# A change to a kernel

A Trainium2 kernel in raw Bass. Each change is traced through the code before it is run; then its result is given, and at the end why.

## The inputs

From the reference program:

~~~python
D_MODEL = 1024
BATCH = 1
SEQ = 256
DEPTH = 1
NSA_HEADS = 8
NSA_KV_GROUPS = 2
NSA_HPG = NSA_HEADS // NSA_KV_GROUPS
NSA_HEAD_DIM = 64
NSA_WIDTH = NSA_HEADS * NSA_HEAD_DIM
NSA_KV_WIDTH = NSA_KV_GROUPS * NSA_HEAD_DIM
CMP_BLK = 32
CMP_STRIDE = 16
CMP_HID = 256
SEL_BLK = 64
N_SEL = 16
WINDOW = 512
Q_BLK = 128
ROPE_THETA = 10000.0
GDN_HEADS = 4
GDN_HEAD_DIM = 128
GDN_WIDTH = GDN_HEADS * GDN_HEAD_DIM
CONV_K = 4
GDN_CHUNK = 64
MIX_WIDTH = NSA_WIDTH + GDN_WIDTH
IN_SPLITS = (NSA_WIDTH, 6 * NSA_KV_WIDTH, 3 * NSA_HEADS, 3 * GDN_WIDTH, GDN_WIDTH, GDN_HEADS, GDN_HEADS)
IN_COLS = NSA_WIDTH + 6 * NSA_KV_WIDTH + 3 * NSA_HEADS + 4 * GDN_WIDTH + 2 * GDN_HEADS
PEER_HEADS = 8
PEER_TOPK = 16
N_KEYS = 128
N_EXPERTS = N_KEYS * N_KEYS
PEER_DKEY = 256
PEER_TBLK = 128
NEG_INF = -1e30
FORCE = 1e4
kernel_name = 'hybrid_nsa_gdn_peer'
_drawn_inputs = setup_inputs
def setup_inputs(seed: int = 0) -> dict:
    key = jax.random.key(seed)
    ks = jax.random.split(key, 20)
    f32 = jnp.float32
    nrm = lambda k, shape, s: jax.random.normal(k, shape, f32) * s
    dt = jnp.exp(jax.random.uniform(ks[10], (DEPTH, GDN_HEADS), f32, math.log(1e-3), math.log(1e-1)))
    return {
        'x': nrm(ks[0], (BATCH, SEQ, D_MODEL), 1.0),
        'attn_norm': 1.0 + nrm(ks[1], (DEPTH, D_MODEL), 0.02),
        'w_in': nrm(ks[2], (DEPTH, D_MODEL, IN_COLS), D_MODEL ** -0.5),
        'nsa_q_gain': 1.0 + nrm(ks[3], (DEPTH, NSA_HEAD_DIM), 0.02),
        'nsa_k_gain': 1.0 + nrm(ks[4], (DEPTH, 3, NSA_HEAD_DIM), 0.02),
        'cmp_pos': nrm(ks[5], (DEPTH, 2, CMP_BLK, NSA_HEAD_DIM), 0.1),
        'cmp_w1': nrm(ks[6], (DEPTH, 2, CMP_BLK * NSA_HEAD_DIM, CMP_HID), (CMP_BLK * NSA_HEAD_DIM) ** -0.5),
        'cmp_w2': nrm(ks[7], (DEPTH, 2, CMP_HID, NSA_HEAD_DIM), CMP_HID ** -0.5),
        'gdn_conv': nrm(ks[8], (DEPTH, CONV_K, 3 * GDN_WIDTH), CONV_K ** -0.5),
        'gdn_a_log': jnp.log(jax.random.uniform(ks[9], (DEPTH, GDN_HEADS), f32, 1.0, 16.0)),
        'gdn_dt_bias': dt + jnp.log(-jnp.expm1(-dt)),
        'gdn_out_gain': 1.0 + nrm(ks[11], (DEPTH, GDN_HEAD_DIM), 0.02),
        'w_out': nrm(ks[12], (DEPTH, MIX_WIDTH, D_MODEL), MIX_WIDTH ** -0.5),
        'ffn_norm': 1.0 + nrm(ks[13], (DEPTH, D_MODEL), 0.02),
        'peer_w_query': nrm(ks[14], (DEPTH, D_MODEL, PEER_HEADS * PEER_DKEY), D_MODEL ** -0.5),
        'peer_subkeys': nrm(ks[15], (DEPTH, 2, N_KEYS, PEER_DKEY // 2), (PEER_DKEY // 2) ** -0.5),
        'peer_u': nrm(ks[16], (DEPTH, N_EXPERTS, D_MODEL), D_MODEL ** -0.5),
        'peer_v': nrm(ks[17], (DEPTH, N_EXPERTS, D_MODEL), 0.5),
    }
def setup_inputs(seed=0):
    import zlib
    import numpy as np
    out = dict(_drawn_inputs(seed))
    spreads = {}
    factors = {'nsa_q_gain': 4.114, 'nsa_k_gain': 4.711}
    for name, (base, spread) in spreads.items():
        noise = np.random.default_rng([zlib.crc32(name.encode()), seed]).standard_normal(out[name].shape)
        drawn = base * np.exp(spread * noise) if base else spread * noise
        out[name] = jnp.asarray(drawn.astype(out[name].dtype))
    for name, factor in factors.items():
        out[name] = (out[name] * factor).astype(out[name].dtype)
    return out
~~~

## The kernel

This version passes the check below. Parts that the changes do not touch are left out, as marked.

~~~python
import math
import numpy as np
import concourse.bass as bass
from concourse import mybir
from concourse.alu_op_type import AluOpType as ALU
from contextlib import ExitStack
F32 = mybir.dt.float32
F32R = mybir.dt.float32r
U32 = mybir.dt.uint32
ACT = mybir.ActivationFunctionType
AX = mybir.AxisListType
P = 128
D, S = 1024, 256
DC = D // P
NT = S // P
HEADS, GROUPS, DH = 8, 2, 64
CMP_BLK, CMP_STRIDE, CMP_HID = 32, 16, 256
NCMP = S // CMP_STRIDE - CMP_BLK // CMP_STRIDE + 1
NC16 = 16
THETA = 10000.0
GH, GD, CONV_K, CHUNK = 4, 128, 4, 64
GW = GH * GD
PH, TOPK, NKEYS = 8, 16, 128
NEG = -1e30
LOWEST = -3.0e38
EPS = 1e-6
SLOT = DC * 512
MISC = 2 * GROUPS * DH + 3 * HEADS + 2 * GH
LEVELS = 6
CONST = {}
def _layout(table, widths):
    at = 0
    for name, n in widths:
        table[name] = (at, at + n)
        at += n
    return at
NCONST = _layout(CONST, [("upper", P), ("nlower", P), ("strict", P), ("nm0", P), ("nm0t", P)]
# ... lines 38 to 40 left out
PARAM = {}
NPARAM = _layout(PARAM, [("gains", 12 * DH), ("kg0", DH), ("outg", GD), ("alog", GH), ("dtb", GH), ("attng", DC),
# ... lines 43 to 45 left out
    def put(name, a):
        lo, hi = CONST[name]
        c[:a.shape[0], lo:hi] = a.reshape(a.shape[0], -1)
# ... lines 49 to 70 left out
    def rope(pos):
        a = pos.astype(np.float32)[..., None] * inv
        return np.concatenate([np.cos(a)] * 2, -1), np.concatenate([-np.sin(a), np.sin(a)], -1)
# ... lines 74 to 82 left out
def keep_constants():
    c = np.zeros((P, 2 * P), np.float32)
    c[:, :P] = np.eye(P)
    c[:, P:] = np.arange(P)[None, :]
    return c
def units():
    out = [(0, br, h, 4) for br in range(2) for h in (0, 4)]
    return out + [(1, br, h, 2) for br in range(2) for h in range(0, 8, 2)]
UNITS = units()
def job_list():
    jobs = [("ssq",), ("misc", 0), ("misc", 1)]
    jobs += [("qkv", b) for b in range(6)]
    jobs += [("gcol",), ("gb", 0), ("gb", 1)]
    jobs += [("l2", b) for b in range(4)]
    jobs += [("qp", 0), ("qp", 1), ("kvp", 0), ("kvp", 1), ("zp", 0), ("zp", 1)]
    jobs += [("kk", 0), ("kk", 1), ("at", 0), ("at", 1), ("kq", 0), ("kq", 1)]
    jobs += [("ktok", 0), ("ktok", 1), ("vtok", 0), ("vtok", 1)]
    jobs += [("kvct", 0), ("kvct", 1), ("qt", 0), ("kt", 0), ("qt", 1), ("kt", 1)]
    gdn = []
    for l in range(1, LEVELS):
        gdn += [[("w", l, 0), ("w", l, 1)], [("pa", l, 0), ("pb", l, 0), ("pa", l, 1), ("pb", l, 1)]]
    gdn += [[("u", 0), ("wt", 0), ("u", 1), ("wt", 1)], [("kv", 0)]]
    for c in range(1, 4):
        gdn += [[("vn", c)], [("o1", c)] + ([("kv", c)] if c < 3 else [])]
        if c % 2:
            gdn[-1] += [("o2", c // 2)]
    nsa = [("h1", 0), ("h1", 1), ("c2k",), ("c2v",), ("s", 0), ("s", 1), ("kct",), ("sc", 0), ("sc", 1)]
    tail = []
    for u in range(len(UNITS) + 2):
        if u >= 2:
            tail.append(("o", u - 2))
        if u < len(UNITS):
            tail.append(("pt", u))
        if u + 2 < len(UNITS):
            tail.append(("s", u + 2))
        if u == 0:
            tail += [("pct", 0), ("pct", 1)]
        if u == 1:
            tail += [("oc", 0), ("oc", 1)]
    nsa += tail
    at = 0
    for i, g in enumerate(gdn):
        jobs += g
        until = len(nsa) * (i + 1) // len(gdn)
        jobs += nsa[at:until]
        at = until
    jobs += [("ot", T, hf) for T in range(NT) for hf in range(2)]
    jobs += [("y", T, hf) for T in range(NT) for hf in range(2)]
    jobs += [("xt", b) for b in range(4)]
    jobs += [("q", b) for b in range(8)]
    jobs += [("sk", T, b) for T in range(NT) for b in range(4)]
    return jobs
JOBS = job_list()
JOB = {j: n for n, j in enumerate(JOBS)}
BANKS = 8
TOPK_LINKS = 16
RSLOTS = 4
NBLK = NKEYS
Q = NBLK // 2 // RSLOTS
G_BANK, A_BANK = 4, 6
SLOTS = 4
LOADS = [("misc", 1), ("qkv", 1), ("qkv", 3), ("qkv", 5), ("qp", 1), ("kvp", 1), ("zp", 1), ("h1", 0), ("h1", 1),
         ("y", 1, 0), ("y", 1, 1), ("q", 1), ("q", 3), ("q", 5), ("q", 7)]
def build(nc, dram, out_d):
# ... lines 147 to 149 left out
    with ctx:
        def sem(name):
            return ctx.enter_context(nc.semaphore(name))
        def sb(name, cols, dt=F32, where=None, parts=P):
            return (where or ctx).enter_context(nc.sbuf_tensor(name, [parts, cols], dt))
        X = sb("X", NT * D)[:, :].rearrange("p (t d) -> p t d", t=NT)
        KEEP = sb("KEEP", 2 * P)
        IDENT, IOTA = KEEP[:, 0:P], KEEP[:, P:2 * P]
        FFNG = sb("FFNG", DC)[:, :]
        MHALF = sb("MHALF", 1)[:, :]
        SUBK = sb("SUBK", 2 * P)[:, :].rearrange("p (h n) -> p h n", h=2)
        PS = ctx.enter_context(nc.psum_tensor("PS", [P, BANKS, 512], F32))
        early = ExitStack()
        W = sb("W", SLOTS * SLOT, where=early)
        ONES = sb("ONES", P, where=early)
        F_COLS = 34000
        FB = sb("FB", F_COLS, where=early)
        top = [0]
        def take(n, at=None):
            lo = top[0] if at is None else at
            if at is None:
                top[0] += n
                assert top[0] <= F_COLS, top[0]
            return FB[:, lo:lo + n]
        early.close()
        C = take(NCONST)
        PR = take(NPARAM)
        def const(name):
            return C[:, CONST[name][0]:CONST[name][1]]
        def param(name):
            return PR[:, PARAM[name][0]:PARAM[name][1]]
        XT_AT = top[0]
        XT = take(DC * S).rearrange("p (c t) -> p c t", c=DC)
        HT = take(DC * S).rearrange("p (c t) -> p c t", c=DC)
        QP_AT = top[0]
        QPW = S + 4
        QP = take(12 * QPW).rearrange("p (b t) -> p b t", b=12)
        CV_AT = top[0]
        CV = take(12 * S).rearrange("p (b t) -> p b t", b=12)
        RN_AT = top[0]
        RN = take(8 * S).rearrange("p (b t) -> p b t", b=8)
        OC_AT = top[0]
        XR = take(NT * 8 * DH).rearrange("p (t h d) -> p t h d", t=NT, d=DH)
        KR = take(NT * 4 * 2 * DH).rearrange("p (t h r d) -> p t h r d", t=NT, r=2, d=DH)
        VSW = take(NT * 4 * DH).rearrange("p (t h d) -> p t h d", t=NT, d=DH)
        GAB = take(NT * 32).rearrange("p (t n) -> p t n", t=NT)
        SG = take(NT * 28).rearrange("p (t n) -> p t n", t=NT)
        Z = take(NT * GW).rearrange("p (t n) -> p t n", t=NT)
        def mat():
            return take(NT * GW).rearrange("p (t h n) -> p t h n", t=NT, h=GH)
        DL, DU, EG, AM, AT_, TI, TT, KBG, KD, VB = (mat() for _ in range(10))
        STATE = take(GW).rearrange("p (h n) -> p h n", h=GH)
        TMP = take(1024)
        TMP2 = take(512)
        KCBD = take(64).rearrange("p (g r n) -> p g r n", g=2, r=2)
        HK = take(64).rearrange("p (c n) -> p c n", c=2)
        HV = take(256).rearrange("p (c g m n) -> p c g m n", c=2, g=2, m=4)
        PC = [take(128) for _ in range(2)]
        KC, KC2, KC3 = take(64), take(128), take(64)
        SQ = take(8 * S, at=XT_AT).rearrange("p (b t) -> p b t", b=8)
        XN = X[:, :, 0:768].rearrange("p t (h d) -> p t h d", d=DH)
        KCV = take(NT * 4 * 2 * DH, at=RN_AT).rearrange("p (t h r d) -> p t h r d", t=NT, r=2, d=DH)
        X2 = take(4 * S, at=XT_AT).rearrange("p (k t) -> p k t", k=4)
        YB = take(2 * 16 * 32, at=XT_AT + 4 * S).rearrange("p (k m g n) -> p k m g n", k=2, m=16, g=2)
        KZ = take(4 * 2 * S, at=CV_AT).rearrange("p (b g r t) -> p b g r t", b=2, g=2, r=2)
        QT = take(NT * 512, at=CV_AT + 8 * S).rearrange("p (a t) -> p a t", a=4)
        CT = [take(NT * GW, at=RN_AT + i * NT * GW).rearrange("p (t h n) -> p t h n", t=NT, h=GH) for i in range(2)]
        SM = [take(512, at=QP_AT + 512 * i) for i in range(2)]
        PT = [take(512, at=QP_AT + 1024 + 512 * i).rearrange("p (b t) -> p b t", b=4) for i in range(3)]
        VBD = take(512, at=QP_AT + 2560).rearrange("p (h d) -> p h d", h=HEADS)
        OC = take(NT * D, at=OC_AT).rearrange("p (t d) -> p t d", t=NT)
        OT = take(DC * S, at=XT_AT + 2048).rearrange("p (c t) -> p c t", c=DC)
        XNORM = take(NT * D, at=RN_AT).rearrange("p (t d) -> p t d", t=NT)
        WW, U, WT, OG, QD = AM, DL, AM, TI, EG
        PCT = take(256)
        SMA = take(320)
        sm_at = [0]
        def small(n):
            lo = sm_at[0]
            sm_at[0] += n
            assert sm_at[0] <= 320
            return SMA[:, lo:lo + n]
# ... lines 232 to 250 left out
        EPSC = small(1)
        GATED = sb("GATED", NKEYS * S)
        H2H, H2L = sb("H2H", DC * S, F32R), sb("H2L", DC * S, F32R)
        TABH, TABL = sb("TABH", 2 * D, F32R), sb("TABL", 2 * D, F32R)
        RING = sb("RING", RSLOTS * D)
        CFH, CFL = sb("CFH", 2 * S, F32R), sb("CFL", 2 * S, F32R)
        H2T = sb("H2T", DC * S)
        ROUTE = sb("ROUTE", 3 * S)
        ROUTE_T = sb("ROUTE_T", 3 * S)
        TOK = sb("TOK", 3 * 16)[:, :].rearrange("p (c q) -> p c q", c=3)
        ONEHOT = sb("ONEHOT", 4 * (P + 64))[:, :].rearrange("p (q n) -> p q n", q=4)
        TOPT = 18432
        QRY = GATED[:, TOPT:TOPT + 16 * S].rearrange("p (b t) -> p b t", b=16)
        SCORES = GATED[:, TOPT + 16 * S:TOPT + 32 * S]
        kt_at = [TOPT + 32 * S]
        def ktake(n):
            kt_at[0] += n
            return GATED[:, kt_at[0] - n:kt_at[0]]
        KS = ktake(2 * NKEYS).rearrange("p (f n) -> p f n", f=2)
        KV_ = ktake(2 * TOPK).rearrange("p (f k) -> p f k", f=2)
        KI = ktake(2 * TOPK).bitcast(U32).rearrange("p (f k) -> p f k", f=2)
        KIF = ktake(2 * TOPK).rearrange("p (f k) -> p f k", f=2)
        CAND = ktake(TOPK * TOPK)
        POS = ktake(TOPK).bitcast(U32)
        POSF = ktake(2 * TOPK).rearrange("p (f k) -> p f k", f=2)
        POSU = ktake(2 * TOPK).bitcast(U32).rearrange("p (f k) -> p f k", f=2)
        EQ = ktake(2 * TOPK * TOPK).rearrange("p (f k a) -> p f k a", f=2, k=TOPK)
        RES = ktake(3 * TOPK).rearrange("p (c k) -> p c k", c=3)
        GSUM = ktake(2 * PH)[:, :]
        CARRIER = ktake(1)
# ... lines 281 to 292 left out
        tab_hi = sem("tab_hi")
# ... lines 294 to 296 left out
        coef_hi, coef_lo = sem("coef_hi"), sem("coef_lo")
        onehot_ready, gate_mm, gated = sem("onehot_ready"), sem("gate_mm"), sem("gated")
        route_exp_in, route_exp, route_ready, route_t = sem("route_exp_in"), sem("route_exp"), sem("route_ready"), sem("route_t")
        route_t_in, h2_ready, h2h_ready, h2l_ready = sem("route_t_in"), sem("h2_ready"), sem("h2h_ready"), sem("h2l_ready")
        topk_link, tok_ready = sem("topk_link"), sem("tok_ready")
        out_ready, out_done = sem("out_ready"), sem("out_done")
        def view(t, offset, *dims):
            a = t[:, 0:1]
            return bass.AP(a.tensor, offset, [list(a.ap[0])] + [list(d) for d in dims])
        def phases(eng, step, finish=None):
            for ph in range(4):
                step(ph, 0)
                with eng.Fori(1, Q - 1) as m:
                    step(ph, m)
                step(ph, Q - 1)
                if finish:
                    finish(ph)
        def wait(eng, semaphore, value):
            if not isinstance(value, int) or value > 0:
                eng.wait_ge(semaphore, value)
        def full(eng, *job):
            eng.wait_ge(ps_full, JOB[job] + 1)
        def evacuated(eng, *job):
            n = JOB[job]
            eng.wait_ge(ps_free[n % BANKS], n // BANKS + 1)
        def bank(*job):
            return PS[:, JOB[job] % BANKS, :]
        def release(ins, *job):
            ins.then_inc(ps_free[JOB[job] % BANKS], 1)
        def wslot(n):
            return W[:, (n % SLOTS) * SLOT:(n % SLOTS + 1) * SLOT]
        block = ctx.enter_context(nc.Block())
        @block.sync
        def _(sp):
            sp.dma_start(XT.rearrange("p c t -> p (c t)"), xt_d).then_inc(xt_in, 16)
            sp.dma_start(W[:, 0:DC * MISC], wmisc_d).then_inc(weights_in[0], 16)
            sp.dma_start(C, consts_d).then_inc(consts_in, 16)
            sp.dma_start(PR, params_d).then_inc(consts_in, 16)
            sp.dma_start(KEEP[:, :], keep_d).then_inc(consts_in, 16)
            for n in range(1, len(LOADS)):
                if n >= SLOTS:
                    full(sp, *LOADS[n - SLOTS])
                sp.dma_start(wslot(n), wslots_d[n - 1]).then_inc(weights_in[n % SLOTS], 16)
                if n == 6:
                    sp.dma_start(FFNG, ffng_d).then_inc(subk_in, 16)
                    sp.dma_start(SUBK.rearrange("p h n -> p (h n)"), subk_d).then_inc(subk_in, 16)
                if n == 9:
                    sp.wait_ge(s["xr_ready"], 4)
                    sp.dma_start(X.rearrange("p t d -> p (t d)"), x_d).then_inc(x_in, 16)
            def table(t_d, i, k):
                a = t_d[0]
                sp.dma_start(RING[:, k * D:(k + 1) * D], bass.AP(a.tensor, i * (P * D), [[D, P], [1, D]]))\
                    .then_inc(table_in[k], 16)
            def step(ph, m):
                for k in range(RSLOTS):
                    b = 4 * m + 4 * Q * ph + k
                    wait(sp, tab_lo_dve, b - RSLOTS + 1)
                    wait(sp, tab_lo_pool, b - RSLOTS + 1)
                    table(u_d if ph < 2 else v_d, b - (0 if ph < 2 else NBLK), k)
            sp.wait_ge(s["xn_ready"], NT)
            phases(sp, step)
            for t in range(NT):
                sp.wait_ge(out_ready, 2 * (t + 1))
                sp.dma_start(out_d[:, t * D:(t + 1) * D], X[:, t]).then_inc(out_done, 16)
            sp.wait_ge(out_done, 16 * NT)
        @block.gpsimd
        def _(pool):
            g = nc.gpsimd
            count = [0]
            def link(ins):
                count[0] += 1
                ins.then_inc(pool_link, 1)
                pool.wait_ge(pool_link, count[0])
            def power(out, in_, shape):
                e = MHALF[0:shape[0], :]
                for _ in range(len(shape) - 2):
                    e = e.unsqueeze(1)
                return g.tensor_tensor(out, in_, e.to_broadcast(shape), ALU.pow)
            link(g.memset(MHALF, -0.5))
            g.memset(QP[:, :, 0:CONV_K - 1], 0.0).then_inc(s["qp_zero"], 1)
            for T in range(NT):
                pool.wait_ge(s["dexp_done"], 2 * T + 2)
                g.tensor_tensor(DL[:, T], DL[:, T], const("strict").unsqueeze(1).to_broadcast([P, GH, P]), ALU.mult)\
                    .then_inc(s["dmask_done"], 1)
                g.tensor_tensor(DU[:, T], DU[:, T], const("upper").unsqueeze(1).to_broadcast([P, GH, P]), ALU.mult)\
                    .then_inc(s["dmask_done"], 1)
            for T in range(NT):
                pool.wait_ge(s["xq_mean"], T + 1)
                power(rs12[:, T], rs12[:, T], [P, 12]).then_inc(s["xq_rstd"], 1)
            pool.wait_ge(s["kqT_ready"], 8)
            pool.wait_ge(s["gls_ready"], 2 * NT)
            for T in range(NT):
                g.tensor_tensor(QD[:, T], EG[:, T], CV[:, 0:4, T * P:(T + 1) * P], ALU.mult).then_inc(s["qd_ready"], 1)
            for l in range(1, LEVELS):
                for T in range(NT):
                    evacuated(pool, "at", T)
                    if l >= 3:
                        full(pool, "w", l - 2, T)
                    if l == 2:
                        full(pool, "kvct", 1)
                    g.tensor_tensor(CT[l % 2][:, T], AT_[:, T],
                                    const(f"mt{l}").unsqueeze(1).to_broadcast([P, GH, P]), ALU.mult)\
                        .then_inc(s["ct_ready"], 1)
                if l == 2:
                    pool.wait_ge(s["kc_mean"], 1)
                    power(kcs[0:32, :], kcs[0:32, :], [32, 1]).then_inc(s["kc_rstd"], 1)
            for T in range(NT):
                pool.wait_ge(s["og_mean"], T + 1)
                power(gr[:, T], gr[:, T], [P, GH]).then_inc(s["og_rstd"], 1)
            for T in range(NT):
                pool.wait_ge(s["x1_mean"], T + 1)
                power(xs[:, T:T + 1], xs[:, T:T + 1], [P, 1]).then_inc(s["x1_rstd"], 1)
            def step(ph, m):
                for k in range(RSLOTS):
                    b = 4 * m + 4 * Q * ph + k
                    pool.wait_ge(tab_hi, 2 * b + 1)
                    lo = k % 2 * D + 512
                    g.tensor_tensor(TABL[:, lo:lo + 512], RING[:, k * D + 512:(k + 1) * D],
                                    TABH[:, lo:lo + 512].bitcast(F32), ALU.subtract).then_inc(tab_lo_pool, 1)
            phases(pool, step)
        @block.tensor
        def _(pe):
            mm = nc.tensor.matmul
            def begin(*job):
                n = JOB[job]
                if n >= BANKS:
                    pe.wait_ge(ps_free[n % BANKS], n // BANKS)
                return bank(*job)
            def end(ins):
                ins.then_inc(ps_full, 1)
            def weights(n):
                pe.wait_ge(weights_in[n % SLOTS], 16 * (n // SLOTS + 1))
                return wslot(n)
            def rows(job, b, lhs, w, lo, n):
                for c in range(DC):
                    last = mm(b[:, 0:n], lhs[:, c], w[:, c, lo:lo + n], start=c == 0, stop=c == DC - 1)
                end(last)
            def transposes(job, b, ins_, ident=IDENT):
                for i, a in enumerate(ins_):
                    last = nc.tensor.transpose(b[:, i * P:(i + 1) * P], a, ident)
                end(last)
            def run(job):
                kind, *a = job
                T = a[-1] if a else 0
# ... lines 441 to 658 left out
            def gates(ph, m, k):
                g = m + Q * (ph - 1)
                for idx in range(4 * k, 4 * k + 4):
                    if idx % 8 == 0:
                        wait(pe, gated, 2 * g - 1 + idx // 8)
                    pe.wait_ge(onehot_ready, 16 * g + idx + 1)
                    o = ONEHOT[:, idx % 4]
                    mm(PS[:, G_BANK + idx // 8, idx % 8 * 64:idx % 8 * 64 + 64], o[:, 0:P], o[:, P:P + 64],
                       start=True, stop=True).then_inc(gate_mm, 1)
            def step(ph, m):
                for k in range(RSLOTS):
                    b = 4 * m + 4 * Q * ph + k
                    if ph in (1, 2):
                        gates(ph, m, k)
                    pe.wait_ge(tab_lo_dve, b + 1)
                    pe.wait_ge(tab_lo_pool, b + 1)
                    hi, lo = (t[:, k % 2 * D:(k % 2 + 1) * D] for t in (TABH, TABL))
                    if ph < 2:
                        wait(pe, gelu_done, b - 1)
                        out = PS[:, A_BANK + k % 2, 0:S]
                        terms = [(hi, H2H), (hi, H2L), (lo, H2H)]
                        for n, (u, h) in enumerate(terms):
                            for c in range(DC):
                                last = mm(out, u[:, c * P:(c + 1) * P], h[:, c * S:(c + 1) * S],
                                          start=n == 0 and c == 0, stop=n == 2 and c == DC - 1)
                    else:
                        pe.wait_ge(coef_lo, b - NBLK + 1)
                        first = ph == 2 and isinstance(m, int) and m == 0 and k == 0
                        final = ph == 3 and isinstance(m, int) and m == Q - 1 and k == RSLOTS - 1
                        for t in range(NT):
                            chi, clo = (x[:, k % 2 * S + t * P:k % 2 * S + (t + 1) * P] for x in (CFH, CFL))
                            for n, (cf, tab) in enumerate(((chi, hi), (chi, lo), (clo, hi))):
                                for hf in range(2):
                                    last = mm(PS[:, 2 * t + hf, :], cf, tab[:, hf * 512:(hf + 1) * 512],
                                              start=first and n == 0, stop=final and n == 2)
                    last.then_inc(blocks_done, 1)
            def finish(ph):
                if ph == 0:
                    pe.wait_ge(route_ready, 1)
                    for c in range(3):
                        for t in range(NT):
                            i = c * NT + t
                            last = nc.tensor.transpose(PS[:, G_BANK + i // 4, i % 4 * P:(i % 4 + 1) * P],
                                                       ROUTE[:, i * P:(i + 1) * P], IDENT)
                    last.then_inc(route_t_in, 1)
# ... lines 704 to 706 left out
        def _(act):
            A = nc.scalar.activation
            def run(job):
                kind, *a = job
                T = a[-1] if a else 0
# ... lines 712 to 803 left out
                elif kind == "xt":
                    evacuated(act, *job)
                    cols = slice(2 * a[0] * S, (2 * a[0] + 2) * S)
                    A(H2H[:, cols], H2T[:, cols], ACT.Copy).then_inc(h2h_ready, 1)
                elif kind == "q":
                    full(act, *job)
# ... lines 810 to 815 left out
            for job in JOBS:
                run(job)
            def gelu(b, k):
                act.wait_ge(blocks_done, b + 1)
                A(view(GATED, b * S, (1, S)), PS[:, A_BANK + k % 2, 0:S], ACT.Gelu_apprx_tanh).then_inc(gelu_done, 1)
            def step(ph, m):
                for k in range(RSLOTS):
                    b = 4 * m + 4 * Q * ph + k
                    act.wait_ge(table_in[k], 16 * (m + Q * ph + 1))
                    wait(act, blocks_done, b - 1)
                    for hf in (1, 0):
                        A(TABH[:, k % 2 * D + hf * 512:k % 2 * D + hf * 512 + 512],
                          RING[:, k * D + hf * 512:k * D + hf * 512 + 512], ACT.Copy).then_inc(tab_hi, 1)
                    if ph < 2:
                        if not isinstance(b, int) or b > 0:
                            gelu(b - 1, k - 1)
                    else:
                        if isinstance(b, int) and b == NBLK:
                            gelu(b - 1, k - 1)
                        if k == 0:
                            act.wait_ge(gated, 2 * Q * (ph - 1))
                        A(CFH[:, k % 2 * S:(k % 2 + 1) * S], view(GATED, (b - NBLK) * S, (1, S)), ACT.Copy)\
                            .then_inc(coef_hi, 1)
            def finish(ph):
                if ph == 0:
                    act.wait_ge(route_exp_in, 1)
                    A(ROUTE[:, 2 * S:3 * S], ROUTE[:, 2 * S:3 * S], ACT.Exp).then_inc(route_exp, 1)
            phases(act, step, finish)
        @block.vector
        def _(dve):
            v = nc.vector
            count = [0]
            def link(ins):
                count[0] += 1
                ins.then_inc(dve_link, 1)
                dve.wait_ge(dve_link, count[0])
            def bc(a, axis, shape):
                return a.unsqueeze(axis).to_broadcast(shape)
            def heads(b, h):
                return b.rearrange("p (h n) -> p h n", h=h)
            def run(job):
                kind, *a = job
                T = a[-1] if a else 0
# ... lines 859 to 1109 left out
                elif kind == "o":
# ... lines 1111 to 1121 left out
                    o = OC[:, t, h0 * DH:(h0 + nh) * DH]
                    v.tensor_tensor(o, o, TMP[:, 0:nh * DH], ALU.add).then_inc(s["oc_nsa"], 1)
                elif kind == "y":
                    t, hf = a
# ... lines 1126 to 1130 left out
                    if hf == 1:
# ... lines 1132 to 1135 left out
                        dve.wait_ge(s["x1_rstd"], t + 1)
                        v.tensor_scalar(XNORM[:, t], X[:, t], xs[:, t:t + 1], None, ALU.mult).then_inc(s["xn_ready"], 1)
                elif kind == "xt":
                    full(dve, *job)
# ... lines 1140 to 1151 left out
            linked = [0]
            def topk(m, k):
                def after(ins, carry=False):
                    linked[0] += 1
                    ins.then_inc(topk_link, 1)
                    dve.wait_ge(topk_link, TOPK_LINKS * m + linked[0])
                    if carry:
                        v.memset(CARRIER, 0.0)
                if k == 0:
                    linked[0] = 0
                if k == 0:
                    after(v.tensor_copy(KS, view(GATED, TOPT + 16 * S + m * 2 * NKEYS, (NKEYS, 2), (1, NKEYS))), carry=True)
                    for f in range(2):
                        ins = v.max(KV_[:, f, 0:8], KS[:, f])
                    after(ins, carry=True)
                    for f in range(2):
                        v.max_index(KI[:, f, 0:8], KV_[:, f, 0:8], KS[:, f])
                    for f in range(2):
                        ins = v.match_replace(KS[:, f], KV_[:, f, 0:8], KS[:, f], LOWEST)
                    after(ins, carry=True)
                elif k == 1:
                    for f in range(2):
                        ins = v.max(KV_[:, f, 8:16], KS[:, f])
                    after(ins, carry=True)
                    for f in range(2):
                        ins = v.max_index(KI[:, f, 8:16], KV_[:, f, 8:16], KS[:, f])
                    after(ins)
                    v.tensor_copy(KIF, KI)
                    after(v.tensor_tensor(CAND.rearrange("p (a b) -> p a b", a=TOPK), bc(KV_[:, 0], 2, [P, TOPK, TOPK]),
                                         bc(KV_[:, 1], 1, [P, TOPK, TOPK]), ALU.add), carry=True)
                elif k == 2:
                    after(v.max(RES[:, 2, 0:8], CAND), carry=True)
                    v.max_index(POS[:, 0:8], RES[:, 2, 0:8], CAND)
                    after(v.match_replace(CAND, RES[:, 2, 0:8], CAND, LOWEST), carry=True)
                    after(v.max(RES[:, 2, 8:16], CAND), carry=True)
                    after(v.max_index(POS[:, 8:16], RES[:, 2, 8:16], CAND))
                    v.tensor_scalar(POSU[:, 0], POS, 4, None, ALU.logical_shift_right)
                    after(v.tensor_scalar(POSU[:, 1], POS, TOPK - 1, None, ALU.bitwise_and))
                    after(v.tensor_copy(POSF, POSU))
                else:
                    shape = [P, 2 * TOPK, TOPK]
                    eq = EQ.rearrange("p f k a -> p (f k) a")
                    after(v.tensor_tensor(eq, bc(IOTA[:, 0:TOPK], 1, shape), bc(POSF.rearrange("p f k -> p (f k)"), 2, shape),
                                         ALU.is_equal))
                    after(v.tensor_tensor(EQ, EQ, bc(KIF, 2, [P, 2, TOPK, TOPK]), ALU.mult))
                    after(v.tensor_reduce(RES[:, 0:2], EQ, AX.X, ALU.add))
                    after(v.tensor_copy(view(ROUTE, m * TOPK, (S, 3), (1, TOPK)), RES))
                    assert linked[0] == TOPK_LINKS
            def multiply(ph, m, bk):
                g = m + Q * (ph - 1)
                dve.wait_ge(gate_mm, 16 * g + 8 * bk + 8)
                o = view(GATED, (ph - 1) * 64 * S + m * 16 + 8 * bk, (S, 64), (1, 8))
                v.tensor_tensor(o, o, PS[:, G_BANK + bk, :].rearrange("p (t i) -> p i t", i=64), ALU.mult).then_inc(gated, 1)
            def onehots(ph, m, k):
                g = m + Q * (ph - 1)
                lo = (ph - 1) * 64
                for q in range(4):
                    idx = 4 * k + q
                    wait(dve, gate_mm, 16 * g + idx - 3)
                    o = ONEHOT[:, q]
                    v.tensor_scalar(o[:, 0:P], IOTA, TOK[:, 1, idx:idx + 1], None, ALU.is_equal)
                    v.tensor_scalar(o[:, P:P + 64], IOTA[:, lo:lo + 64], TOK[:, 0, idx:idx + 1], TOK[:, 2, idx:idx + 1],
                                    ALU.is_equal, ALU.mult).then_inc(onehot_ready, 1)
            def step(ph, m):
                for k in range(RSLOTS):
                    b = 4 * m + 4 * Q * ph + k
                    dve.wait_ge(tab_hi, 2 * b + 2)
                    v.tensor_tensor(TABL[:, k % 2 * D:k % 2 * D + 512], RING[:, k * D:k * D + 512],
                                    TABH[:, k % 2 * D:k % 2 * D + 512].bitcast(F32), ALU.subtract).then_inc(tab_lo_dve, 1)
                    if ph >= 2:
                        dve.wait_ge(coef_hi, b - NBLK + 1)
                        cols = slice(k % 2 * S, (k % 2 + 1) * S)
                        v.tensor_tensor(CFL[:, cols], view(GATED, (b - NBLK) * S, (1, S)), CFH[:, cols].bitcast(F32),
                                        ALU.subtract).then_inc(coef_lo, 1)
                    if ph == 0:
                        topk(m, k)
                    elif ph < 3:
                        if k == 0:
                            if not isinstance(m, int) or m > 0:
                                multiply(ph, m - 1, 1)
                            v.tensor_copy(TOK, view(ROUTE_T, m * 16, (S, 3), (1, 16))).then_inc(tok_ready, 1)
                            dve.wait_ge(tok_ready, m + Q * (ph - 1) + 1)
                        elif k == 2:
                            if isinstance(m, int) and m == 0:
                                dve.wait_ge(gelu_done, NBLK // 2 * ph)
                            multiply(ph, m, 0)
                        onehots(ph, m, k)
            def finish(ph):
                if ph in (1, 2):
                    multiply(ph, Q - 1, 1)
                if ph == 0:
                    gv = ROUTE[:, 2 * S:3 * S].rearrange("p (u k) -> p u k", k=TOPK)
                    shape = [P, 2 * PH, TOPK]
                    link(v.tensor_copy(GSUM, gv[:, :, 0]))
                    v.tensor_tensor(gv, gv, bc(GSUM, 2, shape), ALU.subtract).then_inc(route_exp_in, 1)
                    dve.wait_ge(route_exp, 1)
                    link(v.tensor_reduce(GSUM, gv, AX.X, ALU.add))
                    link(v.reciprocal(GSUM, GSUM))
                    v.tensor_tensor(gv, gv, bc(GSUM, 2, shape), ALU.mult).then_inc(route_ready, 1)
                    dve.wait_ge(route_t_in, 1)
                    v.tensor_copy(ROUTE_T[:, 0:512], PS[:, G_BANK, :])
                    link(v.tensor_copy(ROUTE_T[:, 512:768], PS[:, G_BANK + 1, 0:256]))
            phases(dve, step, finish)
            dve.wait_ge(blocks_done, 2 * NBLK)
            for t in range(NT):
                for hf in range(2):
                    xv = X[:, t, hf * 512:(hf + 1) * 512]
                    v.tensor_tensor(xv, xv, PS[:, 2 * t + hf, :], ALU.add).then_inc(out_ready, 1)
    return
def prepare(inputs):
# ... lines 1262 to 1265 left out
    def kvcols(n):
        return w_in[:, kv0 + n * 128:kv0 + (n + 1) * 128]
# ... lines 1268 to 1271 left out
    def rows(a):
        return np.ascontiguousarray(a.reshape(-1, P, a.shape[1]).transpose(1, 0, 2).reshape(P, -1))
# ... lines 1274 to 1281 left out
    def put(name, a):
        lo, hi = PARAM[name]
        par[:, lo:hi] = a
    kg = i["nsa_k_gain"][0]
    put("gains", np.concatenate([np.tile(i["nsa_q_gain"][0], 8), np.tile(kg[1], 2), np.tile(kg[2], 2)])[None])
# ... lines 1287 to 1302 left out
def kernel(**inputs):
    import concourse.bacc as bacc
    from concourse.bass_utils import run_bass_kernel_spmd
    arrays = prepare(inputs)
    nc = bacc.Bacc("TRN2", target_bir_lowering=False, num_devices=1)
    d = {n: nc.dram_tensor("in_" + n, a.shape, F32, kind="ExternalInput").ap() for n, a in arrays.items()}
    out = nc.dram_tensor("out", (P, NT * D), F32, kind="ExternalOutput").ap()
    build(nc, d, out)
    r = run_bass_kernel_spmd(nc, [{"in_" + n: a for n, a in arrays.items()}], core_ids=[0])
    y = r.results[0]["out"]
    return y.reshape(P, NT, D).transpose(1, 0, 2).reshape(1, S, D)
~~~

## The check

Each version is built for the chip and then run in the instruction-level simulator with its race detector on. The run must end, and the outputs must be finite and agree with the reference within bounds. A version can fail by a data race, a semaphore race, a deadlock, NaN or inf, wrong values, a read of memory that it has not written, or a refusal by the build. The simulator fills memory that was never written with NaN and refuses most reads of bytes that still belong to an earlier tile. The race detector takes semaphore waits and drains, with what follows from them, as order. Queue order serves between TensorE's matmuls and transposes, except in the row-tile case below; on another engine it does not order a compute instruction's write after an earlier compute instruction's read, whatever the distance. It also counts as data races, when nothing orders them, two engines on one PSUM bank and 32-partition quadrant, reads included; two matmuls from different row tiles of one tiling mode into one bank and quadrant; and two Pool instructions in which different Q7 cores both read or both write the same 16 partitions, the cores being counted from each operand's start partition. A wait on an engine's compute instruction covers its earlier compute instructions. Most reads of SBUF or PSUM bytes last written under another tensor's name are refused, padding included.

## Change 1, to the kernel above

~~~diff
--- before.py
+++ after.py
@@ -135,7 +135,8 @@
 JOBS = job_list()
 JOB = {j: n for n, j in enumerate(JOBS)}
 BANKS = 8
-TOPK_LINKS = 16
+TOPK_LINKS = 9
+OH_TOKENS = 8
 RSLOTS = 4
 NBLK = NKEYS
 Q = NBLK // 2 // RSLOTS
@@ -258,7 +259,8 @@
         ROUTE = sb("ROUTE", 3 * S)
         ROUTE_T = sb("ROUTE_T", 3 * S)
         TOK = sb("TOK", 3 * 16)[:, :].rearrange("p (c q) -> p c q", c=3)
-        ONEHOT = sb("ONEHOT", 4 * (P + 64))[:, :].rearrange("p (q n) -> p q n", q=4)
+        ONEHOT2 = H2T[:, 0:OH_TOKENS * P].rearrange("p (q n) -> p q n", q=OH_TOKENS)
+        ONEHOT1 = H2T[:, OH_TOKENS * P:OH_TOKENS * (P + 64)].rearrange("p (q n) -> p q n", q=OH_TOKENS)
         TOPT = 18432
         QRY = GATED[:, TOPT:TOPT + 16 * S].rearrange("p (b t) -> p b t", b=16)
         SCORES = GATED[:, TOPT + 16 * S:TOPT + 32 * S]
@@ -275,7 +277,7 @@
         POSF = ktake(2 * TOPK).rearrange("p (f k) -> p f k", f=2)
         POSU = ktake(2 * TOPK).bitcast(U32).rearrange("p (f k) -> p f k", f=2)
         EQ = ktake(2 * TOPK * TOPK).rearrange("p (f k a) -> p f k a", f=2, k=TOPK)
-        RES = ktake(3 * TOPK).rearrange("p (c k) -> p c k", c=3)
+        RES = ktake(TOPK)
         GSUM = ktake(2 * PH)[:, :]
         CARRIER = ktake(1)
         consts_in, xt_in, x_in, subk_in = sem("consts_in"), sem("xt_in"), sem("x_in"), sem("subk_in")
@@ -299,6 +301,8 @@
         route_exp_in, route_exp, route_ready, route_t = sem("route_exp_in"), sem("route_exp"), sem("route_ready"), sem("route_t")
         route_t_in, h2_ready, h2h_ready, h2l_ready = sem("route_t_in"), sem("h2_ready"), sem("h2h_ready"), sem("h2l_ready")
         topk_link, tok_ready = sem("topk_link"), sem("tok_ready")
+        keys_ready, cand_ready = sem("keys_ready"), sem("cand_ready")
+        places_ready, placed = sem("places_ready"), sem("placed")
         out_ready, out_done = sem("out_ready"), sem("out_done")
         def view(t, offset, *dims):
             a = t[:, 0:1]
@@ -409,11 +413,29 @@
             def step(ph, m):
                 for k in range(RSLOTS):
                     b = 4 * m + 4 * Q * ph + k
+                    if ph >= 2:
+                        pool.wait_ge(coef_hi, b - NBLK + 1)
+                        cols = slice(k % 2 * S, (k % 2 + 1) * S)
+                        g.tensor_tensor(CFL[:, cols], view(GATED, (b - NBLK) * S, (1, S)), CFH[:, cols].bitcast(F32),
+                                        ALU.subtract).then_inc(coef_lo, 1)
                     pool.wait_ge(tab_hi, 2 * b + 1)
                     lo = k % 2 * D + 512
                     g.tensor_tensor(TABL[:, lo:lo + 512], RING[:, k * D + 512:(k + 1) * D],
                                     TABH[:, lo:lo + 512].bitcast(F32), ALU.subtract).then_inc(tab_lo_pool, 1)
-            phases(pool, step)
+                    if ph == 0 and k == 1 and not (isinstance(m, int) and m == 0):
+                        place(m - 1)
+                    if ph == 0 and k == 2:
+                        pool.wait_ge(keys_ready, m + 1)
+                        shape = [P, TOPK, TOPK]
+                        g.tensor_tensor(CAND.rearrange("p (a b) -> p a b", a=TOPK), KV_[:, 0].unsqueeze(2).to_broadcast(shape),
+                                        KV_[:, 1].unsqueeze(1).to_broadcast(shape), ALU.add).then_inc(cand_ready, 1)
+            def place(m):
+                pool.wait_ge(places_ready, m + 1)
+                g.tensor_tensor(EQ, EQ, KIF.unsqueeze(2).to_broadcast([P, 2, TOPK, TOPK]), ALU.mult).then_inc(placed, 1)
+            def finish(ph):
+                if ph == 0:
+                    place(Q - 1)
+            phases(pool, step, finish)
         @block.tensor
         def _(pe):
             mm = nc.tensor.matmul
@@ -658,13 +680,14 @@
                 run(job)
             def gates(ph, m, k):
                 g = m + Q * (ph - 1)
+                pe.wait_ge(onehot_ready, 4 * g + k + 1)
                 for idx in range(4 * k, 4 * k + 4):
                     if idx % 8 == 0:
                         wait(pe, gated, 2 * g - 1 + idx // 8)
-                    pe.wait_ge(onehot_ready, 16 * g + idx + 1)
-                    o = ONEHOT[:, idx % 4]
-                    mm(PS[:, G_BANK + idx // 8, idx % 8 * 64:idx % 8 * 64 + 64], o[:, 0:P], o[:, P:P + 64],
-                       start=True, stop=True).then_inc(gate_mm, 1)
+                    q = idx % OH_TOKENS
+                    last = mm(PS[:, G_BANK + idx // 8, idx % 8 * 64:idx % 8 * 64 + 64], ONEHOT2[:, q], ONEHOT1[:, q],
+                              start=True, stop=True)
+                last.then_inc(gate_mm, 1)
             def step(ph, m):
                 for k in range(RSLOTS):
                     b = 4 * m + 4 * Q * ph + k
@@ -823,19 +846,18 @@
                     b = 4 * m + 4 * Q * ph + k
                     act.wait_ge(table_in[k], 16 * (m + Q * ph + 1))
                     wait(act, blocks_done, b - 1)
-                    for hf in (1, 0):
-                        A(TABH[:, k % 2 * D + hf * 512:k % 2 * D + hf * 512 + 512],
-                          RING[:, k * D + hf * 512:k * D + hf * 512 + 512], ACT.Copy).then_inc(tab_hi, 1)
-                    if ph < 2:
-                        if not isinstance(b, int) or b > 0:
-                            gelu(b - 1, k - 1)
-                    else:
+                    if ph >= 2:
                         if isinstance(b, int) and b == NBLK:
                             gelu(b - 1, k - 1)
                         if k == 0:
                             act.wait_ge(gated, 2 * Q * (ph - 1))
                         A(CFH[:, k % 2 * S:(k % 2 + 1) * S], view(GATED, (b - NBLK) * S, (1, S)), ACT.Copy)\
                             .then_inc(coef_hi, 1)
+                    for hf in (1, 0):
+                        A(TABH[:, k % 2 * D + hf * 512:k % 2 * D + hf * 512 + 512],
+                          RING[:, k * D + hf * 512:k * D + hf * 512 + 512], ACT.Copy).then_inc(tab_hi, 1)
+                    if ph < 2 and not (isinstance(b, int) and b == 0):
+                        gelu(b - 1, k - 1)
             def finish(ph):
                 if ph == 0:
                     act.wait_ge(route_exp_in, 1)
@@ -1149,97 +1171,119 @@
                         .then_inc(h2l_ready, 1)
             for job in JOBS:
                 run(job)
-            linked = [0]
+            marked = [0]
             def topk(m, k):
-                def after(ins, carry=False):
-                    linked[0] += 1
+                def mark(ins):
+                    marked[0] += 1
                     ins.then_inc(topk_link, 1)
-                    dve.wait_ge(topk_link, TOPK_LINKS * m + linked[0])
+                def hold(carry=True):
+                    dve.wait_ge(topk_link, TOPK_LINKS * m + marked[0])
                     if carry:
                         v.memset(CARRIER, 0.0)
+                first = isinstance(m, int) and m == 0
+                scores = [view(GATED, TOPT + 16 * S + m * 2 * NKEYS + f * NKEYS, (1, NKEYS)) for f in range(2)]
                 if k == 0:
-                    linked[0] = 0
-                if k == 0:
-                    after(v.tensor_copy(KS, view(GATED, TOPT + 16 * S + m * 2 * NKEYS, (NKEYS, 2), (1, NKEYS))), carry=True)
+                    marked[0] = 0
+                    if not first:
+                        dve.wait_ge(topk_link, TOPK_LINKS * m)
+                        compare()
                     for f in range(2):
-                        ins = v.max(KV_[:, f, 0:8], KS[:, f])
-                    after(ins, carry=True)
+                        ins = v.max(KV_[:, f, 0:8], scores[f])
+                    mark(ins)
+                    hold()
                     for f in range(2):
-                        v.max_index(KI[:, f, 0:8], KV_[:, f, 0:8], KS[:, f])
+                        v.max_index(KI[:, f, 0:8], KV_[:, f, 0:8], scores[f])
                     for f in range(2):
-                        ins = v.match_replace(KS[:, f], KV_[:, f, 0:8], KS[:, f], LOWEST)
-                    after(ins, carry=True)
+                        ins = v.match_replace(KS[:, f], KV_[:, f, 0:8], scores[f], LOWEST)
+                    mark(ins)
                 elif k == 1:
+                    hold()
                     for f in range(2):
                         ins = v.max(KV_[:, f, 8:16], KS[:, f])
-                    after(ins, carry=True)
+                    mark(ins)
+                    hold()
                     for f in range(2):
                         ins = v.max_index(KI[:, f, 8:16], KV_[:, f, 8:16], KS[:, f])
-                    after(ins)
+                    ins.then_inc(keys_ready, 1)
+                elif k == 2:
+                    if not first:
+                        collect(m - 1)
+                    dve.wait_ge(keys_ready, m + 1)
                     v.tensor_copy(KIF, KI)
-                    after(v.tensor_tensor(CAND.rearrange("p (a b) -> p a b", a=TOPK), bc(KV_[:, 0], 2, [P, TOPK, TOPK]),
-                                         bc(KV_[:, 1], 1, [P, TOPK, TOPK]), ALU.add), carry=True)
-                elif k == 2:
-                    after(v.max(RES[:, 2, 0:8], CAND), carry=True)
-                    v.max_index(POS[:, 0:8], RES[:, 2, 0:8], CAND)
-                    after(v.match_replace(CAND, RES[:, 2, 0:8], CAND, LOWEST), carry=True)
-                    after(v.max(RES[:, 2, 8:16], CAND), carry=True)
-                    after(v.max_index(POS[:, 8:16], RES[:, 2, 8:16], CAND))
+                else:
+                    dve.wait_ge(cand_ready, m + 1)
+                    v.memset(CARRIER, 0.0)
+                    mark(v.max(RES[:, 0:8], CAND))
+                    hold()
+                    v.max_index(POS[:, 0:8], RES[:, 0:8], CAND)
+                    mark(v.match_replace(CAND, RES[:, 0:8], CAND, LOWEST))
+                    hold()
+                    mark(v.max(RES[:, 8:16], CAND))
+                    hold()
+                    mark(v.max_index(POS[:, 8:16], RES[:, 8:16], CAND))
+                    hold(carry=False)
                     v.tensor_scalar(POSU[:, 0], POS, 4, None, ALU.logical_shift_right)
-                    after(v.tensor_scalar(POSU[:, 1], POS, TOPK - 1, None, ALU.bitwise_and))
-                    after(v.tensor_copy(POSF, POSU))
-                else:
-                    shape = [P, 2 * TOPK, TOPK]
-                    eq = EQ.rearrange("p f k a -> p (f k) a")
-                    after(v.tensor_tensor(eq, bc(IOTA[:, 0:TOPK], 1, shape), bc(POSF.rearrange("p f k -> p (f k)"), 2, shape),
-                                         ALU.is_equal))
-                    after(v.tensor_tensor(EQ, EQ, bc(KIF, 2, [P, 2, TOPK, TOPK]), ALU.mult))
-                    after(v.tensor_reduce(RES[:, 0:2], EQ, AX.X, ALU.add))
-                    after(v.tensor_copy(view(ROUTE, m * TOPK, (S, 3), (1, TOPK)), RES))
-                    assert linked[0] == TOPK_LINKS
+                    mark(v.tensor_scalar(POSU[:, 1], POS, TOPK - 1, None, ALU.bitwise_and))
+                    v.tensor_copy(view(ROUTE, 2 * S + m * TOPK, (1, TOPK)), RES)
+                    hold(carry=False)
+                    mark(v.tensor_copy(POSF, POSU))
+                    assert marked[0] == TOPK_LINKS
+            def compare():
+                shape = [P, 2 * TOPK, TOPK]
+                v.tensor_tensor(EQ.rearrange("p f k a -> p (f k) a"), bc(IOTA[:, 0:TOPK], 1, shape),
+                                bc(POSF.rearrange("p f k -> p (f k)"), 2, shape), ALU.is_equal).then_inc(places_ready, 1)
+            def collect(m):
+                dve.wait_ge(placed, m + 1)
+                return v.tensor_reduce(view(ROUTE, m * TOPK, (S, 2), (1, TOPK)), EQ, AX.X, ALU.add)
             def multiply(ph, m, bk):
                 g = m + Q * (ph - 1)
-                dve.wait_ge(gate_mm, 16 * g + 8 * bk + 8)
+                dve.wait_ge(gate_mm, 4 * g + 2 * bk + 2)
                 o = view(GATED, (ph - 1) * 64 * S + m * 16 + 8 * bk, (S, 64), (1, 8))
                 v.tensor_tensor(o, o, PS[:, G_BANK + bk, :].rearrange("p (t i) -> p i t", i=64), ALU.mult).then_inc(gated, 1)
             def onehots(ph, m, k):
                 g = m + Q * (ph - 1)
                 lo = (ph - 1) * 64
-                for q in range(4):
-                    idx = 4 * k + q
-                    wait(dve, gate_mm, 16 * g + idx - 3)
-                    o = ONEHOT[:, q]
-                    v.tensor_scalar(o[:, 0:P], IOTA, TOK[:, 1, idx:idx + 1], None, ALU.is_equal)
-                    v.tensor_scalar(o[:, P:P + 64], IOTA[:, lo:lo + 64], TOK[:, 0, idx:idx + 1], TOK[:, 2, idx:idx + 1],
-                                    ALU.is_equal, ALU.mult).then_inc(onehot_ready, 1)
+                if k == 0:
+                    wait(dve, onehot_ready, 4 * g)
+                    v.tensor_copy(TOK, view(ROUTE_T, m * 16, (S, 3), (1, 16))).then_inc(tok_ready, 1)
+                    dve.wait_ge(tok_ready, g + 1)
+                wait(dve, gate_mm, 4 * g + k - 1)
+                q = 4 * k % OH_TOKENS
+                v.tensor_tensor(ONEHOT2[:, q:q + 4], bc(IOTA, 1, [P, 4, P]), bc(TOK[:, 1, 4 * k:4 * k + 4], 2, [P, 4, P]),
+                                ALU.is_equal)
+                for i in range(4):
+                    idx = 4 * k + i
+                    last = v.tensor_scalar(ONEHOT1[:, q + i], IOTA[:, lo:lo + 64], TOK[:, 0, idx:idx + 1],
+                                           TOK[:, 2, idx:idx + 1], ALU.is_equal, ALU.mult)
+                last.then_inc(onehot_ready, 1)
             def step(ph, m):
                 for k in range(RSLOTS):
                     b = 4 * m + 4 * Q * ph + k
                     dve.wait_ge(tab_hi, 2 * b + 2)
                     v.tensor_tensor(TABL[:, k % 2 * D:k % 2 * D + 512], RING[:, k * D:k * D + 512],
                                     TABH[:, k % 2 * D:k % 2 * D + 512].bitcast(F32), ALU.subtract).then_inc(tab_lo_dve, 1)
-                    if ph >= 2:
-                        dve.wait_ge(coef_hi, b - NBLK + 1)
-                        cols = slice(k % 2 * S, (k % 2 + 1) * S)
-                        v.tensor_tensor(CFL[:, cols], view(GATED, (b - NBLK) * S, (1, S)), CFH[:, cols].bitcast(F32),
-                                        ALU.subtract).then_inc(coef_lo, 1)
                     if ph == 0:
                         topk(m, k)
                     elif ph < 3:
-                        if k == 0:
-                            if not isinstance(m, int) or m > 0:
-                                multiply(ph, m - 1, 1)
-                            v.tensor_copy(TOK, view(ROUTE_T, m * 16, (S, 3), (1, 16))).then_inc(tok_ready, 1)
-                            dve.wait_ge(tok_ready, m + Q * (ph - 1) + 1)
+                        if k == 0 and not (isinstance(m, int) and m == 0):
+                            multiply(ph, m - 1, 1)
                         elif k == 2:
                             if isinstance(m, int) and m == 0:
                                 dve.wait_ge(gelu_done, NBLK // 2 * ph)
                             multiply(ph, m, 0)
-                        onehots(ph, m, k)
+                        if k < 3:
+                            onehots(ph, m, k + 1)
+                        elif not (isinstance(m, int) and m == Q - 1):
+                            onehots(ph, m + 1, 0)
+                        elif ph == 1:
+                            onehots(2, 0, 0)
             def finish(ph):
                 if ph in (1, 2):
                     multiply(ph, Q - 1, 1)
                 if ph == 0:
+                    dve.wait_ge(topk_link, TOPK_LINKS * Q)
+                    compare()
+                    link(collect(Q - 1))
                     gv = ROUTE[:, 2 * S:3 * S].rearrange("p (u k) -> p u k", k=TOPK)
                     shape = [P, 2 * PH, TOPK]
                     link(v.tensor_copy(GSUM, gv[:, :, 0]))
@@ -1251,6 +1295,7 @@
                     dve.wait_ge(route_t_in, 1)
                     v.tensor_copy(ROUTE_T[:, 0:512], PS[:, G_BANK, :])
                     link(v.tensor_copy(ROUTE_T[:, 512:768], PS[:, G_BANK + 1, 0:256]))
+                    onehots(1, 0, 0)
             phases(dve, step, finish)
             dve.wait_ge(blocks_done, 2 * NBLK)
             for t in range(NT):
~~~

### Trace

1. The hunks, in order.
- Constants: `TOPK_LINKS` 16→9; `OH_TOKENS = 8`.
- `ONEHOT` (own tensor) becomes `ONEHOT2` and `ONEHOT1`, both inside `H2T`.
- `RES` shrinks to 16 columns.
- New semaphores: `keys_ready`, `cand_ready`, `places_ready`, `placed`.
- Pool takes over the CFL subtraction, the CAND sum and the EQ product.
- PE `gates`: one wait and one increment per four tokens.
- ACT: CFH now precedes TABH in phases 2 and 3.
- DVE: `topk` is regrouped, `compare`/`collect` are delayed by one m, and `onehots` is batched and runs one k ahead.

2. Space. `H2T` has 2048 columns. ONEHOT2 takes 0:1024 and ONEHOT1 takes 1024:1536, which is 8·64 columns, so both fit. ONEHOT was the last `sb`, so its removal moves nothing. The bytes are written under the name H2T before any gate matmul reads them.

3. Is H2T still being read when `onehots(1, 0, 0)` writes it in `finish(0)`? ACT reads it for H2H and signals `h2h_ready`. PE's phase 0 blocks consume H2H and H2L; their waits and the q reads are in lines left out. DVE has passed `route_t_in`, which PE signals after all phase 0 blocks. No printed later reader of the old H2T exists.

4. Link count per m. k=0 marks max and match_replace (2), k=1 marks max (3), and k=3 marks max, match_replace, max, max_index, the and, and POSF (9). That equals `TOPK_LINKS`. Waits at m=0 are 1, 2, 3, 4, 5, 6, 7, 8. At m=1 `compare` waits for 9, and at m=15 for 135. `finish(0)` waits for 144.

5. Top-k reads after writes, at m=5.
- KV_[0:8] is held at 46 before max_index. KS from match_replace is held at 47 before k=1's max. KV_[8:16] is held at 48.
- KI is ready at `keys_ready` 6, waited on before `v.tensor_copy(KIF, KI)`.
- POS is held at 52 and POSU at 53. RES was already final at 51 when it is copied to ROUTE.
- Each max or max_index after a wait still has a memset carrier in front, or `compare` in m≥1.

The scores are read through a register offset, at the same columns `m*256 + f*128` that the KS copy read.

6. The first max writes KV_ without the old KS copy's completion wait. Could earlier DVE accesses of those bytes be open? TABL's `tab_hi >= 2` wait stands in front. ACT reaches it only after all its jobs, among them q jobs that wait for PE; PE's q jobs consume what DVE made at xt. The sk code is left out, but its scores were read at this same point by the removed copy, so the read needs no order that has been lost in printed lines.

7. Top-k writes after reads on DVE. KV_, KI, POS and RES are overwritten in m+1 after `topk_link >= 9(m+1)`, which covers every earlier DVE instruction. KS likewise. EQ: `collect(m-2)` runs at k=2 of m-1, before the marks of its k=3, so the wait of 9m before `compare` covers it.
The max_index that reads CAND directly before match_replace rewrites CAND keeps its exact old operands and neighbours; this pair is not altered by the diff.

8. CAND across engines. Pool waits for `keys_ready` m+1, incremented at DVE's k=1 after all of DVE's CAND accesses of m-1. DVE then waits for `cand_ready` m+1. KV_ is rewritten only after that wait. Both handoffs are ordered in each direction.

9. EQ and KIF across engines, at m=1. DVE k=0 runs `compare`, making `places_ready` 1. Pool k=1 runs `place(0)`, which waits for 1 and makes `placed` 1. DVE k=2 runs `collect(0)`, which waits for 1, then overwrites KIF. Pool's read of KIF(0) is thus complete. At the end `compare` gives 16, Pool's `finish` runs `place(15)`, and `collect(15)` waits for 16 and is linked before gv is read. Can this circle? Pool's k=1 needs only ACT's TABH and DVE's k=0; DVE's k=2 needs only ACT's TABH and Pool's k=1. Pool k=2 needs DVE k=1, and DVE k=3 needs Pool k=2. All of it points backwards.
The reduce writes ROUTE at m·16 and S+m·16, and the RES copy writes 2S+m·16, matching the old three rows.

10. Pool operands: SBUF only, all starting at partition 0, so each Q7 core keeps its own partitions. The Trainium skill's GPSIMD page warns that consecutive Pool instructions are no barrier between cores, but no Pool instruction here reads another core's partitions.

11. One-hot slots. Batch n = 4g+k uses half n%2. It waits for `gate_mm` n-1, meaning batch n-2 is done. For n=0 and 1 the wait is dropped and nothing is open. n=2 waits for 1, n=64 for 63. PE's batch n waits for `onehot_ready` n+1, whose increment is on the last tensor_scalar and covers the ONEHOT2 write. TOK is replaced after `onehot_ready >= 4g`, then `tok_ready >= g+1`. The sequence k+1, then (m+1, 0), then `onehots(2, 0, 0)` produces 128 batches, with none after phase 2's m=15.

12. PSUM gate banks 4 and 5. `multiply` bank 0 waits for 4g+2 and bank 1 for 4g+4, the counts after tokens 0–7 and 8–15. PE's wait for `gated` is still inside the idx loop: 2g-1 before idx 0, 2g before idx 8. The first gate matmul follows `onehot_ready` 1, which is after both ROUTE_T copies out of these banks. The banks stay exclusive.

13. Progress. PE at block b needs onehots from DVE step b-1; that step waits for batch b-2's gates, and k=0's multiply in DVE step b waits for the gates of PE step b-1. None asks for a later step. At b=128 ACT waits for block 127 and for `gated` 32 before any TABH. DVE reaches `multiply(1, 15, 1)` after `tab_hi` 256, already issued, and `gate_mm` 63 and 64, which PE provides at blocks 126 and 127. So 32 arrives. At b=192 the same holds with `gate_mm` 128 from block 191 giving `gated` 64.

14. CFL on Pool. ACT waits for `blocks_done` b-1 before CFH, and Pool follows `coef_hi`, so block b-2 has finished reading that CFL half. PE waits for `coef_lo`, which implies CFH is written. ACT rewrites CFH only after block b-2, which needed Pool's read. Pool's GATED reads are of blocks gated already, while phase 2 `multiply` writes blocks 64–127.

15. GATED scratch begins at block 72. `gelu(64)` already needs block 64, hence `onehot_ready` 1, hence the end of all top-k work including `placed` 16. The scratch is dead by then.

16. Weighing: no fault was met in the printed lines. The riskiest new access is Pool's in-place EQ product beside DVE's delayed `compare` and `collect`; `dve.wait_ge(placed, m + 1)` with the wait of 9m closes it. What remains is the left-out sk code and the builder's view of register-offset max operands. The forecast is a pass.

Verdict before the run: it passes the check (chance of passing: 84 in 100).

### Result

The version passed the check.

## Why change 1 passed

A near version failed with a data race:

~~~text
RaceCondition: Single-core race (core 0)
WRITE(TOK) without proper synchronization with prior op READ(TOK) which is DVE instruction #894, but this WRITE is only synchronized with DVE instructions through #892.
Prior Instruction I-5014 : DVE TensorScalarPtr out=[dt.float32@H2T_set+1024:[[2048, 128], [1, 64]]] in=[dt.float32@KEEP_set+128:[[256, 128], [1, 64]], dt.float32@TOK_set+8:[[48, 128], [1, 1]], dt.float32@TOK_set+40:[[48, 128], [1, 1]]] op0=AluOpType.is_equal reverse0=False op1=AluOpType.mult reverse1=False apply_transpose=False is_tensor_scalar_addr=False is_scalar_tensor_tensor=False is_tensor_tensor_scan=False negate_second_output=False 
[cut]
~~~

From that version to this one:

~~~diff
--- before.py
+++ after.py
@@ -1245,4 +1245,5 @@
                 lo = (ph - 1) * 64
                 if k == 0:
+                    wait(dve, onehot_ready, 4 * g)
                     v.tensor_copy(TOK, view(ROUTE_T, m * 16, (S, 3), (1, 16))).then_inc(tok_ready, 1)
                     dve.wait_ge(tok_ready, g + 1)
~~~

The place most easily broken is the one small TOK buffer, now that one-hots run one k ahead. At k=3 DVE calls `onehots(ph, m + 1, 0)`, which overwrites TOK. The reads of TOK by batches k=2 and k=3 of m were issued shortly before. The waits that stand there are `gate_mm` 4g+2, in `multiply(ph, m, 0)` and again inside batch 3, and the `tab_hi` wait of k=3, which ACT gives only after PE's block of k=1. Among the one-hot batches of m they cover only batches 0 and 1.

The near version's message fits this. The unsynchronized reader writes H2T+1024 and reads TOK+8 and TOK+40, so it is token 8, the first `tensor_scalar` of batch k=2.

`wait(dve, onehot_ready, 4 * g)` closes it. With the new g, 4g increments have been issued, the last on the final `tensor_scalar` of the previous k=3, and a wait on it covers DVE's earlier instructions. At g=0 nothing is open and `wait` drops the value.

Before change 1, the TOK copy at k=0 followed `multiply(ph, m - 1, 1)` (or the one in `finish`). Its `gate_mm` wait required all 16 gate matmuls of the previous group, each behind `onehot_ready`, so every TOK read was done.

The deciding rule comes from the check: outside TensorE, queue order does not order a compute instruction's write after an earlier compute instruction's read. What the near version does on a chip is not run.

The trace in hindsight. The forecast was right. Step 11 decided it: "TOK is replaced after `onehot_ready >= 4g`", with 128 batches, which recounts as 2·16·4. Step 16 ranked the EQ exchange as the riskiest access; the near version shows that TOK was at least as exposed.

Step 7 is false in "keeps its exact old operands": the RES operand moved from `RES[:, 2, 0:8]` to `RES[:, 0:8]`. The CAND pair was thus closed on sameness, not on an ordering line, and the pass settles it for the check only.

Steps 3 and 6 rested on left-out H2T and sk lines; the pass settles those for the check too. The counts 9, 135, 144, 63 and 64, and scratch start 18432/256 = 72, all recount.

To carry over. When a producer is moved one step ahead over a single-buffered operand, list the waits that stand before its overwrite in the new order and check that they cover the last reader on the same engine, because a consumer's wait that used to come first may now come after it.
